# A change to a kernel

A Trainium2 kernel in raw Bass. Each change is traced through the code before it is run; then its result is given, and at the end why.

## The inputs

From the reference program:

~~~python
D_MODEL = 1024
BATCH = 1
SEQ = 512
DEPTH = 1
CHUNK = 64
HEAD_DIM = 64
RWKV_HEADS = 8
D_RWKV = RWKV_HEADS * HEAD_DIM
DECAY_LORA = 64
ICLR_LORA = 64
DECAY_SCALE = 0.606531
GN_EPS = 64e-5
ATT_HEADS = 8
D_ATT = ATT_HEADS * HEAD_DIM
IDX_HEADS = 8
IDX_DIM = 64
TOPK_MAX = 256
Q_BLOCK = 128
NORM_EPS = 1e-6
N_RWKV_COLS = 3 * D_RWKV + DECAY_LORA + ICLR_LORA + D_RWKV
N_DSA_COLS = 3 * D_ATT + D_ATT + IDX_HEADS * IDX_DIM + IDX_DIM + IDX_HEADS
N_MERGE_COLS = 2 * D_MODEL
N_IN = N_RWKV_COLS + N_DSA_COLS + N_MERGE_COLS
RWKV_SPLITS = (D_RWKV, 2 * D_RWKV, 3 * D_RWKV, 3 * D_RWKV + DECAY_LORA,
               3 * D_RWKV + DECAY_LORA + ICLR_LORA)
DSA_SPLITS = (D_ATT, 2 * D_ATT, 3 * D_ATT, 4 * D_ATT,
              4 * D_ATT + IDX_HEADS * IDX_DIM,
              4 * D_ATT + IDX_HEADS * IDX_DIM + IDX_DIM)
_first_inputs = first_inputs
_narrow_inputs = first_inputs
GRID_W = 64
CTX_LEN = 256
D_MIX = D_MODEL
CONV_CH = D_MIX // 2
CONV_WIDTH = 31
def setup_inputs(seed=0):
    out = dict(first_inputs(seed))
    for name, value in second_inputs(seed + 1).items():
        if name != "x":
            out[name + "_2"] = value
    for name, value in third_inputs(seed + 2).items():
        if name != "x":
            out[name + "_3"] = value
    return out
def setup_inputs(seed=0):
    import zlib
    import numpy as np
    out = dict(_drawn_inputs(seed))
    spreads = {}
    factors = {'q_gain': 5.89,
     'k_gain': 7.6,
     'b_mod_2': 2.92,
     'norm_mix_g_2': 8.0,
     'conv_b_2': 7.84,
     'conv_ln_g_2': 8.0,
     'conv_ln_b_2': 8.0,
     'rpb_2': 8.0,
     'norm_ffn_g_2': 6.184}
    for name, (base, spread) in spreads.items():
        noise = np.random.default_rng([zlib.crc32(name.encode()), seed]).standard_normal(out[name].shape)
        drawn = base * np.exp(spread * noise) if base else spread * noise
        out[name] = jnp.asarray(drawn.astype(out[name].dtype))
    for name, factor in factors.items():
        out[name] = (out[name] * factor).astype(out[name].dtype)
    return out
~~~

## The kernel

This version passes the check below. Parts that the changes do not touch are left out, as marked.

~~~python
from contextlib import ExitStack
import numpy as np
import concourse.bass as bass
from concourse import mybir
F32 = mybir.dt.float32
ALU = mybir.AluOpType
ACT = mybir.ActivationFunctionType
AXX = mybir.AxisListType.X
MUL, ADD, SUB, MAX, MIN = ALU.mult, ALU.add, ALU.subtract, ALU.max, ALU.min
P = 128
T = 512
D = 1024
KD = D // P
TB = T // P
L = 256
HD = 64
BIG = 1e30
BANKS = 8
# ... lines 19 to 21 left out
E_ = 16
CAP = 64
# ... lines 24 to 26 left out
        self.sem, self.total, self.base = sem, 0, 0
# ... lines 28 to 30 left out
    def at(self, n):
        return self.base + n
# ... lines 33 to 35 left out
    def __call__(self, ins, sig=None, step=1):
# ... lines 37 to 40 left out
    def after(self, sig, n):
        self.eng.wait_ge(sig.sem, sig.at(n))
# ... lines 43 to 70 left out
class Chip:
# ... lines 72 to 75 left out
        self.xT = sb("xT", [P, KD, T])
# ... lines 77 to 82 left out
        self.mod2 = sb("mod2", [P, 48, 2])
        self.sm = sb("small", [P, 192])
        self.eps = sb("eps", [P, 4])
        self.ps = ctx.enter_context(nc.psum_tensor("ps", [P, BANKS, 512], F32))
# ... lines 87 to 100 left out
    def v(self, name, i=0, n=None):
        a, w = AT[name]
        return self.vec[:, a + i:a + i + (n or 1)]
    def m(self, name):
        i = MASKS.index(name)
        return self.msk[:, i * P:(i + 1) * P]
    def m4(self, name):
        return self.m(name).unsqueeze(1).to_broadcast([P, 4, P])
    def slot(self, i, n=1, kt=None):
        a = self.W[:, i:i + n, :].rearrange("p s n -> p (s n)")
        return a.rearrange("p (k t) -> p k t", t=T)
# ... lines 112 to 128 left out
    def block_view(self, i):
        _, kt, c = self.plan[i]
        return self.ring[:, i % RING, 0:kt * c].rearrange("p (k c) -> p k c", k=kt)
    def block_wait(self, eng, i):
        eng.wait_ge(*self.arrived[i])
# ... lines 134 to 147 left out
def project(ch, nblocks, tiles, ahead=RING, extra_sync=None, vector_after=None, scalar_after=None):
    nc = ch.nc
    first = ch.used
    R = BANKS
# ... lines 152 to 164 left out
    for n, t in enumerate(tiles):
        ch.free_at[first + t[0]] = (ready.sem, ready.at(n + 1))
    with nc.Block() as block:
# ... lines 168 to 173 left out
        def _(pe):
            last = -1
            for n, t in enumerate(tiles):
                b, kind, where, src, ntok, ev = t
                i = first + b
                if b != last:
                    ch.block_wait(pe, i)
# ... lines 181 to 189 left out
                bank = ch.ps[:, n % R, :]
# ... lines 191 to 228 left out
    ch.used = first + nblocks
# ... lines 230 to 233 left out
def normalise(ch, src, dst, ntok, gain, shift, width=D):
# ... lines 235 to 318 left out
def block1_rwkv_projection(ch):
# ... lines 320 to 322 left out
    for b, (dst, first) in enumerate(outs):
        for j in range(1 if first == 12 else 4):
# ... lines 325 to 329 left out
            def part_v(v, dve, ps, sig, t8=t8, mu=mu, o=dst[:, j, :]):
                v(dve.tensor_copy(o[:, 0:1], t8[:, 0:1]))
                v(dve.scalar_tensor_tensor(o[:, 1:T], ps[:, 0:T - 1], mu, t8[:, 1:T], MUL, ADD), sig)
            tiles.append((b, "T", j * P, ch.hT, T, (part_a, part_v)))
    project(ch, 5, tiles, ahead=0)
def rwkv_prepare(ch):
# ... lines 336 to 346 left out
    ps = ch.ps
    with nc.Block() as block:
# ... lines 349 to 354 left out
        def _(dve):
# ... lines 356 to 363 left out
            for j in range(4):
                v(dve.tensor_tensor_scan(t4[:, j, :], keep, t2[:, j, :], 0.0, MUL, ADD), cum_ready)
# ... lines 366 to 371 left out
            for j in range(4):
                v(dve.tensor_scalar(t3[:, j, :], t3[:, j, :], 1.0, ch.v("k_a", j), SUB, MUL))
                v(dve.scalar_tensor_tensor(t3[:, j, :], t3[:, j, :], 1.0, kT[:, j, :], ADD, MUL))
# ... lines 375 to 423 left out
def rwkv_transpose(ch):
    nc, ps = ch.nc, ch.ps
    pairs = [(ch.slot(6), ch.slot(9)), (ch.slot(7), ch.slot(10)), (ch.slot(2), ch.slot(11)),
             (ch.slot(4), ch.rslot(7))]
    turned, copied = ch.counters("turned", "turned_copied")
    with nc.Block() as block:
        @block.tensor
        def _(pe):
            for n in range(16):
# ... lines 433 to 435 left out
                for j in range(4):
                    ins = pe.transpose(ps[:, n % 4, j * P:(j + 1) * P], src[:, j, (n % 4) * P:(n % 4 + 1) * P],
                                       ch.m("ident"))
                ins.then_inc(turned.sem, 1)
                turned.total += 1
        @block.scalar
        def _(act):
            a = Line(act, ch.S["scalar_step"])
            for n in range(16):
                a.after(turned, n + 1)
                a(act.copy(pairs[n // 4][1][:, n % 4, :], ps[:, n % 4, :]), copied)
def rwkv_within_chunks(ch):
    nc, ps = ch.nc, ch.ps
# ... lines 449 to 454 left out
    I4 = ch.m4("ident")
    products, evacuated = ch.counters("chunk_products", "chunk_evacuated")
    def head(half, b):
        h = 4 * half + b
        return h, slice(64 * (h % 2), 64 * (h % 2) + 64), h // 2
    def tok(s):
        return slice(s * P, (s + 1) * P)
    def steps(half):
        def gram(left, right):
            def f(b, s):
                h, rows, j = head(half, b)
                return left[rows, j, tok(s)], right[rows, j, tok(s)]
# ... lines 467 to 474 left out
        return [
            (gram(nT, bT), "mask", [(d, "mL16")]), (gram(bT, nT), "mask", [(xd, "mU16"), (xo, "mUoff")]),
            (gram(kdT, nT), "mask", [(lk, "mU")]),
            (mm(xd, d), "copy", d2), (mm(d, xd), "copy", xd2),
            (mm(d2, inv), "add", (inv, inv)),
            (mm(xd2, d2), "copy", d), (mm(d2, xd2), "copy", xd),
            (mm(d, inv), "add", (inv, inv)),
            (mm(xd, d), "copy", d2), (mm(d2, inv), "add", (inv, inv)),
            ("turn", "copy", xd2), (mm(xo, xd2), "copy", d2),
            (mm(d2, inv), "add", (d, inv)), (mm(d2, d), "add", (d, inv)), (mm(d2, d), "add", (d, inv)),
            (value(lk), "value", xd), ("w2", "w2", None), ("w1", "w1", None),
        ]
    with nc.Block() as block:
        @block.tensor
        def _(pe):
            n = 0
            for half in range(2):
                for left_right, how, _ in steps(half):
                    for b in range(4):
                        if n >= 4:
                            pe.wait_ge(evacuated.sem, evacuated.at(n - 3))
                        h, rows, j = head(half, b)
                        bank = ps[:, n % BANKS, :]
                        for s in range(4):
                            if left_right == "turn":
                                ins = pe.transpose(bank[:, tok(s)], inv[:, b, s, :], ch.m("ident"))
                            elif left_right == "w2":
                                ins = pe.matmul(bank[:, s * HD:(s + 1) * HD], d[:, b, s, :], xd[:, b, s, 0:HD],
                                                start=True, stop=True)
                            elif left_right == "w1":
                                ins = pe.matmul(bank[rows, tok(s)], nN[:, s, h * HD:(h + 1) * HD],
                                                d[:, b, s, :], start=True, stop=True)
                            else:
                                left, right = left_right(b, s)
                                ins = pe.matmul(bank[:, s * right.shape[-1]:(s + 1) * right.shape[-1]],
# ... lines 510 to 514 left out
        def _(dve):
            v = Line(dve, ch.S["vector_step"])
            n = 0
            for half in range(2):
                for left_right, how, out in steps(half):
                    for b in range(4):
                        h, rows, j = head(half, b)
                        v.after(products, n + 1)
                        flat = ps[:, n % BANKS, :]
                        bank = flat.rearrange("p (s t) -> p s t", t=P)
                        if how == "mask":
                            if len(out) == 2:
                                v(dve.tensor_tensor(out[0][0][:, b], bank, ch.m4(out[0][1]), MUL))
                                v(dve.tensor_tensor(inv[:, b], out[0][0][:, b], I4, ADD))
                            v(dve.tensor_tensor(out[-1][0][:, b], bank, ch.m4(out[-1][1]), MUL), evacuated)
                        elif how == "copy":
                            v(dve.tensor_copy(out[:, b], bank), evacuated)
                        elif how == "add":
                            v(dve.tensor_tensor(out[0][:, b], bank, out[1][:, b], ADD), evacuated)
                        elif how == "value":
                            v(dve.tensor_copy(xd[:, b, :, 0:HD], flat[:, 0:4 * HD].rearrange("p (s t) -> p s t", t=HD)),
                              evacuated)
                        elif how == "w2":
                            v(dve.tensor_copy(w2[:, :, h * HD:(h + 1) * HD],
                                              flat[:, 0:4 * HD].rearrange("p (s t) -> p s t", t=HD)), evacuated)
                        elif how == "w1":
                            v(dve.tensor_copy(w1T[rows, j, :], flat[rows, :]), evacuated)
                        n += 1
def rwkv_chain(ch):
    nc, ps = ch.nc, ch.ps
# ... lines 545 to 552 left out
    with nc.Block() as block:
        @block.tensor
        def _(pe):
            for c in range(7):
                s, rows = c // 2, slice(64 * (c % 2), 64 * (c % 2) + 64)
                if c > 0:
                    pe.wait_ge(s_ready.sem, s_ready.at(c + 1))
                    for j in range(4):
                        ins = pe.matmul(ps[rows, 0, j * P:(j + 1) * P], w1T[:, j, c * 64:(c + 1) * 64],
# ... lines 562 to 565 left out
                for j in range(4):
                    cols = slice(j * P, (j + 1) * P)
                    pe.matmul(ps[:, 1, cols], kN[rows, s, cols], vN[rows, s, cols], start=True, stop=False)
                    ins = pe.matmul(ps[:, 1, cols], bN[rows, s, cols], u[rows, s, cols], start=False, stop=True)
# ... lines 570 to 578 left out
        def _(dve):
            v = Line(dve, ch.S["vector_step"])
            v(dve.memset(states[0], 0.0), s_ready)
            for c in range(8):
                s, rows = c // 2, slice(64 * (c % 2), 64 * (c % 2) + 64)
                if c > 0:
                    v.after(u_sum, c)
                    v(dve.tensor_tensor(u[rows, s, :], ps[rows, 0, :], u[rows, s, :], ADD), u_ready)
                if c < 7:
                    v.after(s_sum, c + 1)
                    v(dve.tensor_tensor(tmp, ps[:, 1, :].rearrange("p (j t) -> p j t", t=P), bd, MUL))
                    v(dve.tensor_tensor(tmp, tmp, states[c], ADD))
                    v(dve.tensor_tensor(states[c + 1], tmp, end[:, :, c:c + 1].to_broadcast([P, 4, P]), MUL),
                      s_ready)
def rwkv_output(ch):
    nc, ps = ch.nc, ch.ps
# ... lines 595 to 603 left out
    with nc.Block() as block:
        @block.tensor
        def _(pe):
            for j in range(4):
                for e in range(2):
                    rows = slice(64 * e, 64 * e + 64)
                    for i, key in enumerate((bT, kdT)):
# ... lines 611 to 615 left out
                        for s in range(4):
                            cols = slice(s * P, (s + 1) * P)
                            ins = pe.matmul(ps[:, 2 * e + i, cols], key[rows, j, cols], rdT[rows, j, cols],
# ... lines 619 to 624 left out
                bank = 4 + j % 2
                for c in range(8):
                    pe.matmul(ps[:, bank, c * 64:(c + 1) * 64], states[c][:, j, :], rdT[:, j, c * 64:(c + 1) * 64],
                              start=c == 0, stop=False, skip_group_check=True)
                for e in range(2):
                    rows, hc = slice(64 * e, 64 * e + 64), slice((2 * j + e) * HD, (2 * j + e + 1) * HD)
                    for s in range(4):
                        cols = slice(s * P, (s + 1) * P)
                        pe.matmul(ps[rows, bank, cols], u[:, s, hc], mb[2 * e][:, s, :], start=False, stop=False,
                                  skip_group_check=True)
                        ins = pe.matmul(ps[rows, bank, cols], vN[:, s, hc], mb[2 * e + 1][:, s, :],
# ... lines 636 to 649 left out
        def _(dve):
# ... lines 651 to 657 left out
            for j in range(4):
                v.after(sums, j + 1)
                v(dve.scalar_tensor_tensor(cen[:, j, :], ps[:, j, :], -1.0 / HD, yT[:, j, :], MUL, ADD), cen_out)
# ... lines 661 to 663 left out
            for j in range(4):
                v(dve.tensor_scalar(cen[:, j, :], cen[:, j, :], ch.v("gn_w", j), ch.v("gn_b", j), MUL, ADD))
            v(dve.tensor_tensor(cen, cen, bonus, ADD))
# ... lines 667 to 669 left out
        def _(act):
            a = Line(act, ch.S["scalar_step"])
            for j in range(4):
                a.after(y_sum, j + 1)
                a(act.copy(yT[:, j, :], ps[:, 4 + j % 2, :]), y_out)
# ... lines 675 to 681 left out
def head_norm(ch, tiles, mask, width, eps_col=0):
    nc, ps = ch.nc, ch.ps
# ... lines 684 to 718 left out
def attention(ch, units, scale, sinks=False, sync_body=None):
    nc, ps = ch.nc, ch.ps
# ... lines 721 to 724 left out
    scores, softened, taken_max, expd, normed, turned, copied, summed, taken = ch.counters(
# ... lines 726 to 732 left out
    with nc.Block() as block:
# ... lines 734 to 738 left out
        def _(pe):
            for i in range(N + 3):
                if i < N:
# ... lines 742 to 744 left out
                    for k, c0 in u["keys"]:
                        n = k.shape[-1] if len(k.shape) == 2 else k.shape[-1] * k.shape[-2]
                        bank, off = 2 * (i % 2) + c0 // 512, c0 % 512
                        ins = pe.matmul(ps[:, bank, off:off + n], u["q"], k, start=True, stop=True)
                    ins.then_inc(scores.sem, 1)
                    scores.total += 1
                if 2 <= i < N + 2:
# ... lines 752 to 755 left out
                    for t in range(u["cols"] // P):
                        ins = pe.transpose(ps[:, 4 + t // 4, (t % 4) * P:(t % 4 + 1) * P],
                                           S[(i - 2) % 3][:, t * P:(t + 1) * P], ch.m("ident"))
                    ins.then_inc(turned.sem, 1)
                    turned.total += 1
                if i >= 3:
# ... lines 762 to 766 left out
                    for t, val in enumerate(vs):
                        ins = pe.matmul(ps[u["rows"], 6 + gi % 2, u["col"]:u["col"] + P], val,
# ... lines 769 to 772 left out
        def _(dve):
            v = Line(dve, ch.S["vector_step"])
            for i in range(N + 5):
                if i < N:
# ... lines 777 to 779 left out
                    if i >= 3:
                        v.after(turned, i - 2)
# ... lines 782 to 784 left out
                    for n, (b, c0, w) in enumerate(u["biases"]):
                        v(dve.scalar_tensor_tensor(s[:, c0:c0 + w], both[:, c0:c0 + w], scale, b, MUL, ADD),
# ... lines 787 to 795 left out
                if 1 <= i < N + 1:
                    u, stat = units[i - 1], st[:, (i - 1) % 4, :]
                    v.after(expd, i)
                    if sinks:
                        v(dve.tensor_tensor(stat[:, 2:3], stat[:, 2:3], stat[:, 4:5], ADD))
# ... lines 801 to 807 left out
        def _(act):
            a = Line(act, ch.S["scalar_step"])
            for i in range(N + 2):
# ... lines 811 to 816 left out
                if i >= 2:
                    u = units[i - 2]
                    a.after(turned, i - 1)
# ... lines 820 to 822 left out
                    a(act.copy(pT[(i - 2) % 2][:, 0:u["cols"]], both[:, 0:u["cols"]]), copied)
# ... lines 824 to 838 left out
def dsa_scores(ch):
    nc, ps = ch.nc, ch.ps
# ... lines 841 to 843 left out
    dots, relus, added = ch.counters("index_dots", "index_relus", "index_added")
    units = [(s, h) for s in range(1, 4) for h in range(8)]
    with nc.Block() as block:
        @block.tensor
        def _(pe):
            for i, (s, h) in enumerate(units):
                if i >= 4:
                    pe.wait_ge(relus.sem, relus.at(i - 3))
                rows, n = slice(64 * (h % 2), 64 * (h % 2) + 64), P * (s + 1)
                pe.matmul(ps[:, i % 4, 0:n], iq[rows, h // 2, s * P:(s + 1) * P], ik[rows, 0, 0:n],
# ... lines 854 to 856 left out
        def _(act):
            a = Line(act, ch.S["scalar_step"])
            for i, (s, h) in enumerate(units):
                a.after(dots, i + 1)
                if i >= 4:
                    a.after(added, i - 3)
# ... lines 863 to 865 left out
        def _(dve):
            v = Line(dve, ch.S["vector_step"])
            for i, (s, h) in enumerate(units):
# ... lines 869 to 871 left out
                if h == 0:
                    v(dve.tensor_scalar(score[:, s, 0:n], rel[:, i % 4, 0:n], w, None, MUL), added)
                else:
                    v(dve.scalar_tensor_tensor(score[:, s, 0:n], rel[:, i % 4, 0:n], w, score[:, s, 0:n], MUL, ADD),
                      added)
def dsa_select(ch):
    score, bias = ch.slot(8), ch.slot(7)
    best = ch.sm[:, 152:160]
    def run(v, dve):
        v(dve.tensor_copy(bias[:, 0, 0:P], ch.m("adm")))
        for s in range(1, 4):
            n = P * (s + 1)
            row = score[:, s, 0:n]
            v(dve.tensor_tensor(row[:, n - P:n], row[:, n - P:n], ch.m("adm"), ADD))
# ... lines 886 to 890 left out
def dsa_attention(ch):
    q, k, v, gate, bias, out = (ch.slot(0), ch.slot(1), ch.slot(3), ch.slot(4), ch.slot(7), ch.slot(11))
    units = []
    for h in range(8):
        rows, j = slice(64 * (h % 2), 64 * (h % 2) + 64), h // 2
        for s in range(4):
# ... lines 897 to 899 left out
            units.append(dict(
                q=q[rows, j, s * P:(s + 1) * P], keys=[(k[rows, j, 0:n], 0)],
                biases=[(bias[:, s, 0:n], 0, n)], plain=[], cols=n,
                values=[v[:, t, h * HD:(h + 1) * HD] for t in range(s + 1)],
                rows=rows, col=s * P, close=close if h % 2 == 1 and s == 3 else None))
    attention(ch, units, HD ** -0.5)
def block1(ch):
# ... lines 907 to 911 left out
    normalise(ch, ch.xT, ch.hT, T, gain, shift)
# ... lines 913 to 934 left out
    for b in range(2):
        for j in range(4):
            def part(v, dve, ps, sig, n=4 * b + j):
                v(dve.tensor_tensor(tmp[:, n % 4, :], ps, gb[:, n, :], MUL), sig)
                v(dve.tensor_tensor(merged[:, n, :], merged[:, n, :], tmp[:, n % 4, :], ADD))
# ... lines 940 to 942 left out
    for b in range(2):
        for j in range(4):
            def part(v, dve, ps, sig, n=4 * b + j):
                v(dve.scalar_tensor_tensor(ch.xT[:, n, :], ps, ch.mod1[:, 16 + n:17 + n], ch.xT[:, n, :], MUL, ADD), sig)
# ... lines 947 to 955 left out
def block2_modulation(ch):
    src = ch.sm[:, 8:24].rearrange("p (k c) -> p k c", c=2)
    tiles = [modulation_tile(ch, b, src, 2, ch.mod2[:, 4 * b:4 * b + 4, :], ch.v("b_mod_2", 4 * b, 4))
             for b in range(12)]
    project(ch, 12, tiles)
def block2_gains(ch):
    with ch.nc.Block() as block:
        @block.vector
        def _(dve):
            v = Line(dve, ch.S["vector_step"])
            for o, j, c, g in ((24, 8, 0, "norm_mix_g_2"), (32, 8, 1, "norm_mix_g_2"), (40, 32, 0, "norm_ffn_g_2")):
                v(dve.scalar_tensor_tensor(ch.sm[:, o:o + 8], ch.mod2[:, j:j + 8, c], 1.0, ch.v(g, 0, 8), ADD, MUL))
def conv_taps(ch, vpad, y):
    def run(v, dve):
        for j in range(4):
            for w in range(31):
                src, tap = vpad[:, j, w:w + T], ch.v("conv_w_2", 4 * w + j)
                if w == 0:
                    v(dve.tensor_scalar(y[:, j, :], src, tap, ch.v("conv_b_2", j), MUL, ADD))
                else:
                    v(dve.scalar_tensor_tensor(y[:, j, :], src, tap, y[:, j, :], MUL, ADD))
    return run
def conv_norm(ch, y):
    nc, ps = ch.nc, ch.ps
# ... lines 980 to 1015 left out
def neighbourhood_attention(ch):
# ... lines 1017 to 1030 left out
    for h in range(8):
        rows, j = slice(64 * (h % 2), 64 * (h % 2) + 64), h // 2
        def prepare(line, dve, h=h):
            line.after(loaded, 16 * (h + 1))
            t = tab[h % 2].rearrange("p (r c) -> p r c", c=64)
            line(dve.tensor_tensor(t, t, ch.m("win")[:, 0:64].unsqueeze(1).to_broadcast([P, 14, 64]), ADD))
        for s in range(4):
            def close(line, dve, ps, sig, j=j):
                line(dve.tensor_copy(out[:, j, :], ps), sig)
            units.append(dict(
                q=q[rows, j, s * P:(s + 1) * P], keys=[(k[rows, j, 0:512], 0), (k[rows, j, 512:768], 512)],
                biases=[(tab[h % 2][:, (6 - 2 * s) * 64:(6 - 2 * s) * 64 + 512], 0, 512)], plain=[(512, 256)],
                cols=768, values=[v[:, t, h * HD:(h + 1) * HD] for t in range(6)],
                rows=rows, col=s * P, close=close if h % 2 == 1 and s == 3 else None,
                prepare=prepare if s == 0 else None))
    attention(ch, units, HD ** -0.5, sync_body=load)
def block2_mixer(ch):
# ... lines 1048 to 1056 left out
    normalise(ch, ctxT, hcT, L, [ch.sm[:, 32 + i:33 + i] for i in range(8)], [ch.mod2[:, i, 1:2] for i in range(8)])
    normalise(ch, ch.xT, ch.hT, T, [ch.sm[:, 24 + i:25 + i] for i in range(8)], [ch.mod2[:, i, 0:1] for i in range(8)])
# ... lines 1059 to 1069 left out
        def part_a(a, act, ps, sig, j=j):
            a(act.activation(sig_g[:, j, :], ps, ACT.Sigmoid), sig)
        def part_v(v_, dve, ps, sig, j=j):
# ... lines 1073 to 1079 left out
    project(ch, 5, tiles, vector_after=conv_taps(ch, vpad, y))
# ... lines 1081 to 1083 left out
    for b in range(2):
        for j in range(4):
            def part(v_, dve, ps, sig, n=4 * b + j):
                v_(dve.scalar_tensor_tensor(ch.xT[:, n, :], ps, ch.mod2[:, 16 + n, 0:1], ch.xT[:, n, :], MUL, ADD), sig)
            tiles.append((b, "T", j * P, ch.slot(7, 2), T, (None, part)))
    project(ch, 2, tiles)
def route(ch):
    nc, ps = ch.nc, ch.ps
    wr = ch.slot(2).rearrange("p a t -> p (a t)")[:, 0:128].rearrange("p (k e) -> p k e", e=E_)
    hN = ch.slot(0, 2).rearrange("p a t -> p (a t)").rearrange("p (s d) -> p s d", d=D)
    aff, place = (ch.slot(3)[:, i, 0:64].rearrange("p (s e) -> p s e", e=E_) for i in (0, 1))
    row, sel, pos = (ch.slot(4)[0:E_, i, :] for i in (0, 1, 2))
    best = ch.sm[0:E_, 152:160]
    st = ch.sm[:, 96:104].rearrange("p (i s) -> p i s", s=4)
    aux, turned, copied, steps, expd = ch.counters("aux_loaded", "route_turned", "route_copied", "route_steps",
                                                  "route_exp")
    with nc.Block() as block:
# ... lines 1101 to 1105 left out
        def _(pe):
            pe.wait_ge(aux.sem, aux.at(16))
            for s in range(4):
                for k in range(KD):
                    ins = pe.matmul(ps[:, 0, s * E_:(s + 1) * E_], ch.hT[:, k, s * P:(s + 1) * P], wr[:, k, :],
                                    start=k == 0, stop=k == KD - 1)
            ins.then_inc(turned.sem, 1)
            for n in range(8):
                if n >= 4:
                    pe.wait_ge(copied.sem, copied.at(n - 3))
                for j in range(4):
                    k, s = 4 * (n % 2) + j, n // 2
                    ins = pe.transpose(ps[:, 1 + n % 4, j * P:(j + 1) * P], ch.hT[:, k, s * P:(s + 1) * P], ch.m("ident"))
                ins.then_inc(turned.sem, 1)
            pe.wait_ge(steps.sem, steps.at(1))
            for s in range(4):
                ins = pe.transpose(ps[0:E_, 5, s * P:(s + 1) * P], aff[:, s, :], ch.m("ident"))
            ins.then_inc(turned.sem, 1)
            pe.wait_ge(steps.sem, steps.at(2))
            for s in range(4):
                ins = pe.transpose(ps[:, 6, s * E_:(s + 1) * E_], pos[:, s * P:(s + 1) * P], ch.m("ident")[0:E_, 0:E_])
            ins.then_inc(turned.sem, 1)
            turned.total += 11
        @block.scalar
        def _(act):
            a = Line(act, ch.S["scalar_step"])
            a.after(expd, 1)
            a(act.activation(aff, aff, ACT.Exp), expd)
            for n in range(8):
                a.after(turned, n + 2)
                a(act.copy(hN[:, n // 2, (n % 2) * 512:(n % 2 + 1) * 512], ps[:, 1 + n % 4, :]), copied)
        @block.vector
        def _(dve):
            v = Line(dve, ch.S["vector_step"])
            v.after(turned, 1)
            logits = ps[:, 0, 0:64].rearrange("p (s e) -> p s e", e=E_)
            wide = st[:, 0, :].unsqueeze(2).to_broadcast([P, 4, E_])
            v(dve.tensor_reduce(st[:, 0, :], logits, AXX, MAX))
            v(dve.tensor_tensor(aff, logits, wide, SUB), expd)
            v.after(expd, 2)
            v(dve.tensor_reduce(st[:, 0, :], aff, AXX, ADD))
            v(dve.reciprocal(st[:, 0, :], st[:, 0, :]))
            v(dve.tensor_tensor(aff, aff, wide, MUL), steps)
            v.after(turned, 10)
            v(dve.tensor_copy(row, ps[0:E_, 5, :]))
            for _ in range(CAP // 8):
                v(dve.max(best, row))
                v(dve.match_replace(row, best, row, -1.0))
            v(dve.tensor_scalar(sel, row, 0.0, None, ALU.is_lt))
            v(dve.tensor_tensor_scan(pos, ch.eps[0:E_, 3:4].to_broadcast([E_, T]), sel, 0.0, MUL, ADD))
            v(dve.tensor_tensor(pos, pos, sel, MUL), steps)
            v.after(turned, 11)
            v(dve.tensor_copy(place, ps[:, 6, 0:64].rearrange("p (s e) -> p s e", e=E_)))
def experts(ch):
    nc, ps = ch.nc, ch.ps
    hN = ch.slot(0, 2).rearrange("p a t -> p (a t)").rearrange("p (s d) -> p s d", d=D)
# ... lines 1162 to 1168 stand in the diff
    hidT = ch.slot(7)[:, 0:2, :].rearrange("p a (i q c) -> p a i q c", q=2, c=CAP)
    y = ch.slot(7)[:, 2, :]
    iota = ch.m("iota")
    first = ch.used
    (oh_ready, gathered, xs_ready, gate_up, silus, hid_ready, turned, hidT_ready, down, y_ready,
     pw_ready, pw_turned, pwT_ready, scattered, added) = ch.counters(
        "onehot_ready", "gathered", "xs_ready", "gate_up_done", "silus", "hidden_ready", "hidden_turned",
        "hiddenT_ready", "down_done", "y_ready", "scatter_ready", "scatter_turned", "scatterT_ready", "scattered",
        "residual_added")
    for e in range(E_):
        for i in range(8):
            ch.free_at[first + 12 * e + i] = (gate_up.sem, gate_up.at(4 * e + i // 2 + 1))
        for i in range(4):
            ch.free_at[first + 12 * e + 8 + i] = (down.sem, down.at(4 * e + i + 1))
    with nc.Block() as block:
        @block.sync
        def _(sp):
# ... lines 1186 to 1196 stand in the diff
                                        start=s == 0, stop=s == 3)
# ... lines 1198 to 1231 stand in the diff
                            ins = pe.matmul(ps[64 * q:64 * q + 64, 7, :], hidT[:, f // 8, f % 4, (f // 4) % 2, :],
# ... lines 1233 to 1283 stand in the diff
    block2_gains(ch)
    block2_mixer(ch)
    normalise(ch, ch.xT, ch.hT, T, [ch.sm[:, 40 + i:41 + i] for i in range(8)], [ch.mod2[:, 24 + i, 0:1] for i in range(8)])
    route(ch)
    experts(ch)
    normalise(ch, ch.xT, ch.xT, T, [ch.v("norm_final_g_2", i) for i in range(8)], None)
def block2_plan(A):
    out = blocks(A["w_mod_2"], 0, 6144) + blocks(A["w_in_2"], 0, 2560) + blocks(A["w_out_2"], 0, 1024)
    for e in range(E_):
        g, u = blocks(A["w_gate_2"][e], 0, FE), blocks(A["w_up_2"][e], 0, FE)
        out += g[0:2] + u[0:2] + g[2:4] + u[2:4]
        for i in range(4):
            w = A["w_down_2"][e, i * 512:(i + 1) * 512, :].rearrange("(k p) c -> p k c", p=P)
            out.append(([(w, 0, D)], 4, D))
    return out
def even_gating(ch):
    nc, ps = ch.nc, ch.ps
    u, z = ch.slot(0, 2), ch.slot(4, 2)
    v = ch.slot(2, 2).rearrange("p a t -> p (a t)").rearrange("p (s d) -> p s d", d=D)
    c = ch.slot(6, 2).rearrange("p a t -> p (a t)")
    gain, shift, bs, ws = c[:, 0:D], c[:, D:2 * D], c[:, 2 * D:2 * D + 512], c[:, 2 * D + 512:3 * D]
    tmp = ch.slot(8)
    stats = ch.sm[:, 0:48].rearrange("p (s i c) -> p s i c", s=4, c=6)
    mv = ch.sm[:, 48:56].rearrange("p (s c) -> p s c", c=2)
    loaded, var_ready, root, normed, mixed = ch.counters("aux_loaded", "var_ready", "ln_root", "ln_normed", "mixed")
    with nc.Block() as block:
        @block.sync
        def _(sp):
            sp.dma_start(c[:, 0:3 * D], ch.A["gmlp"]).then_inc(loaded.sem, 16)
            loaded.total += 16
        @block.vector
        def _(dve):
            line = Line(dve, ch.S["vector_step"])
            for s in range(4):
                for i in range(2):
                    line(dve.bn_stats(stats[:, s, i, :], v[:, s, i * 512:(i + 1) * 512]))
                line(dve.bn_aggr(mv[:, s, :], stats[:, s].rearrange("p i c -> p (i c)")),
# ... lines 1321 to 1324 left out
            for s in range(4):
                line(dve.tensor_scalar(v[:, s, :], v[:, s, :], mv[:, s, 0:1], mv[:, s, 1:2], SUB, MUL))
                line(dve.tensor_tensor(v[:, s, :], v[:, s, :], gain, MUL))
                line(dve.tensor_tensor(v[:, s, :], v[:, s, :], shift, ADD), normed)
            for k in range(8):
# ... lines 1330 to 1333 left out
                line(dve.tensor_tensor(t.rearrange("p (s t) -> p s t", t=P),
                                       ps[:, k, :].rearrange("p (s t) -> p s t", t=P), b, ADD))
# ... lines 1336 to 1353 left out
def window_attention(ch):
# ... lines 1355 to 1364 left out
    for h in range(8):
        g = h // 4
        def prepare(line, dve, h=h):
            if h == 0:
                line.after(loaded, 16)
            line(dve.scalar_tensor_tensor(bias[h % 2], dist, -2.0 ** -(h + 1), mask, MUL, ADD))
        for s in range(4):
# ... lines 1372 to 1375 left out
            units.append(dict(
                q=q[:, h, s * P:(s + 1) * P], keys=[(k[:, g, t0 * P:t1 * P], 0)],
                biases=[(bias[h % 2][:, c0:c0 + n], 0, n)], plain=[], cols=n,
                values=[v[:, t, g * P:(g + 1) * P] for t in range(t0, t1)], rows=slice(0, P), col=s * P,
                close=close if s == 3 else None, prepare=prepare if s == 0 else None, sink=ch.v("attn_sink_3", h)))
    attention(ch, units, P ** -0.5, sinks=True, sync_body=load)
def add_to_stream(ch, source, per, nblocks):
    tiles = []
    for b in range(nblocks):
        for j in range(per):
            def part(v, dve, ps, sig, n=per * b + j):
                v(dve.tensor_tensor(ch.xT[:, n, :], ps, ch.xT[:, n, :], ADD), sig)
            tiles.append((b, "T", j * P, source, T, (None, part)))
    project(ch, nblocks, tiles)
def even_layer(ch):
    normalise(ch, ch.xT, ch.hT, T, [ch.v("norm_g_even_3", i) for i in range(8)], None)
# ... lines 1392 to 1427 left out
def odd_project(ch, G):
# ... lines 1429 to 1433 left out
    for d, dst in ((0, F), (1, B)):
        for j in range(4):
# ... lines 1436 to 1439 left out
            def part_v(v, dve, ps, sig, o=dst[:, j, :], k=kd[d][:, j, :], lb=lb, om=om):
                v(dve.tensor_scalar(o, o, om, lb, MUL, ADD))
                v(dve.tensor_scalar(k, o, -1.0, 1.0, MUL, ADD), sig)
# ... lines 1443 to 1448 left out
    def scans(v, dve, ps, sig):
        v(dve.memset(keep, 1.0))
        v(dve.memset(keep.rearrange("p (c t) -> p c t", t=64)[:, :, 0:1], 0.0))
        for j in range(4):
            v(dve.tensor_tensor_scan(F[:, j, :], keep, F[:, j, :], 0.0, MUL, ADD))
        for j in range(4):
            v(dve.tensor_tensor_scan(B[:, j, ::-1], keep, B[:, j, ::-1], 0.0, MUL, ADD), sig if j == 3 else None)
    def exps(a, act, ps, sig):
# ... lines 1457 to 1460 left out
        a(act.copy(I[:, 0, :], ps), sig)
# ... lines 1462 to 1477 left out
def odd_recurrence(ch, G):
    nc, ps = ch.nc, ch.ps
# ... lines 1480 to 1488 left out
    turned, natural, kv, stepped, grams, masked, summed, squared, sums, rooted, done = ch.counters(
        "end_keys_turned", "end_keys_natural", "kv_products", "states_stepped", "odd_grams", "odd_masked",
        "odd_summed", "odd_squared", "odd_sums", "odd_rooted", "odd_heads_done")
    with nc.Block() as block:
        @block.tensor
        def _(pe):
            for d in range(2):
                for s in range(4):
                    for h in range(4):
                        ins = pe.transpose(ps[:, 4 * d + s, h * P:(h + 1) * P], ed[d][:, h, s * P:(s + 1) * P],
                                           ch.m("ident"))
                ins.then_inc(turned.sem, 1)
                turned.total += 1
            def gram(h):
# ... lines 1503 to 1505 left out
                for d in range(2):
                    for s in range(4):
                        cols = slice(s * P, (s + 1) * P)
# ... lines 1509 to 1511 left out
            def output(h):
# ... lines 1513 to 1515 left out
                bank = 4 + h % 2
                for s in range(4):
                    pe.matmul(ps[:, bank, s * P:(s + 1) * P], I[:, s, h * P:(h + 1) * P], aT[h % 2][:, s, :],
                              start=s == 0, stop=False, skip_group_check=True)
                for c in range(8):
                    cols = slice(c * 64, (c + 1) * 64)
                    for d in range(2):
                        if (c > 0) if d == 0 else (c < 7):
                            ins = pe.matmul(ps[:, bank, cols], state(d, c)[:, h, :], qd[d][:, h, cols], start=False,
# ... lines 1525 to 1531 left out
            for i in range(7):
                for d in range(2):
                    c = i if d == 0 else 7 - i
                    s, rows = c // 2, slice(64 * (c % 2), 64 * (c % 2) + 64)
# ... lines 1536 to 1539 left out
                    for h in range(4):
                        cols = slice(h * P, (h + 1) * P)
                        ins = pe.matmul(ps[:, d, cols], ed[d][rows, s, cols], I[rows, s, cols], start=True, stop=True)
# ... lines 1543 to 1558 left out
        def _(dve):
            v = Line(dve, ch.S["vector_step"])
            def mask(h):
# ... lines 1562 to 1567 left out
                v(dve.tensor_tensor(aT[h % 2], aT[h % 2], b[1], ADD), masked)
# ... lines 1569 to 1574 left out
            for i in range(7):
                for d in range(2):
# ... lines 1577 to 1582 left out
                    else:
                        v(dve.tensor_tensor(new, state(d, c), end[d][:, :, c:c + 1].to_broadcast([P, 4, P]), MUL))
                        v(dve.tensor_tensor(new, new, got, ADD), stepped)
# ... lines 1586 to 1593 left out
        def _(act):
            a = Line(act, ch.S["scalar_step"])
            for d in range(2):
                a.after(turned, d + 1)
                for s in range(4):
                    a(act.copy(ed[d][:, s, :], ps[:, 4 * d + s, :]), natural)
# ... lines 1600 to 1604 left out
def odd_layer(ch):
    normalise(ch, ch.xT, ch.hT, T, [ch.v("norm_g_odd_3", i) for i in range(8)], None)
# ... lines 1607 to 1611 left out
def block3(ch):
    even_layer(ch)
    odd_layer(ch)
    normalise(ch, ch.xT, ch.xT, T, [ch.v("final_norm_g_3", i) for i in range(8)], None)
# ... lines 1616 to 1626 left out
        ch = Chip(nc, ctx, A, plan(A))
# ... lines 1628 to 1633 left out
def write_out(ch, out):
    done = ch.counter("output_written")
    with ch.nc.Block() as block:
        @block.sync
        def _(sp):
            sp.dma_start(out.rearrange("(k p) t -> p k t", p=P), ch.xT[:, :, :]).then_inc(done.sem, 16)
# ... lines 1640 to 1643 left out
def laid_out(inputs):
# ... lines 1645 to 1654 left out
    arrays["xT"] = np.ascontiguousarray(np.asarray(inputs["x"])[0].T)
# ... lines 1656 to 1668 left out
    rows = [np.broadcast_to(np.asarray(inputs[n]).reshape(1, -1), (P, np.asarray(inputs[n]).size))
            for n in ("gmlp_ln_g_3", "gmlp_ln_b_3", "gmlp_b_s_3")]
    mixers = np.asarray(inputs["gmlp_w_s_3"])[0].transpose(2, 0, 1).reshape(P, 512)
    arrays["gmlp"] = np.ascontiguousarray(np.concatenate(rows + [mixers], 1))
# ... lines 1673 to 1685 left out
~~~

## The check

Each version is built for the chip and then run in the instruction-level simulator with its race detector on. The run must end, and the outputs must be finite and agree with the reference within bounds. A version can fail by a data race, a semaphore race, a deadlock, NaN or inf, wrong values, a read of memory that it has not written, or a refusal by the build. The simulator fills memory that was never written with NaN and refuses most reads of bytes that still belong to an earlier tile.

## Change 1, to the kernel above

~~~diff
--- before.py
+++ after.py
@@ -1162,7 +1162,7 @@
     aff, place = (ch.slot(3)[:, i, 0:64].rearrange("p (s e) -> p s e", e=E_) for i in (0, 1))
     oh = ch.slot(4)[:, 0, 0:256].rearrange("p (s c) -> p s c", c=CAP)
     pw = ch.slot(4)[:, 1, :].rearrange("p (s c) -> p s c", c=P)
-    pwT = ch.slot(4)[:, 2, :]
+    pwT = ch.slot(4)[:, 2, :], ch.slot(4)[:, 3, :]
     xs = ch.slot(5)[:, 0, :].rearrange("p (k c) -> p k c", c=CAP)
     sil = ch.slot(6)[:, 0:2, :]
     hid = ch.slot(6)[:, 2:4, :]
@@ -1186,11 +1186,10 @@
             ch.stream(sp, first + 12 * E_ + RING)
         @block.tensor
         def _(pe):
-            for e in range(E_):
-                b0 = first + 12 * e
+            def gather(e):
                 pe.wait_ge(oh_ready.sem, oh_ready.at(e + 1))
                 if e > 0:
-                    pe.wait_ge(added.sem, added.at(8 * e))
+                    pe.wait_ge(xs_ready.sem, xs_ready.at(e))
                 for k in range(KD):
                     for s in range(4):
                         ins = pe.matmul(ps[:, 0, k * CAP:(k + 1) * CAP], hN[:, s, k * P:(k + 1) * P], oh[:, s, :],
@@ -1198,34 +1197,69 @@
                 ins.then_inc(gathered.sem, 1)
                 gathered.total += 1
                 pe.wait_ge(pw_ready.sem, pw_ready.at(e + 1))
+                if e > 1:
+                    pe.wait_ge(added.sem, added.at(8 * (e - 1)))
+                elif e == 1:
+                    pe.wait_ge(pwT_ready.sem, pwT_ready.at(1))
                 for s in range(4):
                     ins = pe.transpose(ps[:, 5, s * P:(s + 1) * P], pw[:, s, :], ch.m("ident"))
                 ins.then_inc(pw_turned.sem, 1)
                 pw_turned.total += 1
+            def gate_and_up(e, n):
+                b0 = first + 12 * e + 2 * n
+                w = [ch.block_view(b0 + q) for q in range(2)]
+                ch.block_wait(pe, b0)
+                ch.block_wait(pe, b0 + 1)
+                if e > 0:
+                    pe.wait_ge(hid_ready.sem, hid_ready.at(2 * e - 1 + n // 2))
+                for k in range(KD):
+                    for q in range(2):
+                        ins = pe.matmul(ps[64 * q:64 * q + 64, 1 + n, :], xs[:, k, :], w[q][:, k, :],
+                                        start=k == 0, stop=k == KD - 1)
+                ins.then_inc(gate_up.sem, 1)
+                gate_up.total += 1
+            def scatter(e):
+                pe.wait_ge(y_ready.sem, y_ready.at(e + 1))
+                for n in range(8):
+                    q, bank = n // 4, 5 + n % 2
+                    if n < 2:
+                        pe.wait_ge(hidT_ready.sem, hidT_ready.at(2 * e + 2))
+                    else:
+                        pe.wait_ge(added.sem, added.at(8 * e + n - 1))
+                    rows = slice(64 * q, 64 * q + 64)
+                    pe.matmul(ps[:, bank, :], y[rows, (n % 4) * P:(n % 4 + 1) * P], pwT[e % 2][rows, :], start=True,
+                              stop=True).then_inc(scattered.sem, 1)
+                    scattered.total += 1
+            gather(0)
+            for e in range(E_):
                 pe.wait_ge(xs_ready.sem, xs_ready.at(e + 1))
-                for n in range(4):
-                    w = [ch.block_view(b0 + 2 * n + q) for q in range(2)]
-                    ch.block_wait(pe, b0 + 2 * n)
-                    ch.block_wait(pe, b0 + 2 * n + 1)
-                    for k in range(KD):
-                        for q in range(2):
-                            ins = pe.matmul(ps[64 * q:64 * q + 64, 1 + n, :], xs[:, k, :], w[q][:, k, :],
-                                            start=k == 0, stop=k == KD - 1)
-                    ins.then_inc(gate_up.sem, 1)
-                    gate_up.total += 1
-                for p in range(2):
-                    pe.wait_ge(hid_ready.sem, hid_ready.at(2 * e + p + 1))
-                    if p == 0:
-                        pe.wait_ge(pwT_ready.sem, pwT_ready.at(e + 1))
-                    for i in range(4):
-                        ins = pe.transpose(ps[:, 5 + p, i * P:(i + 1) * P], hid[:, p, i * P:(i + 1) * P], ch.m("ident"))
-                    ins.then_inc(turned.sem, 1)
-                    turned.total += 1
+                gate_and_up(e, 0)
+                gate_and_up(e, 1)
+                if e > 0:
+                    scatter(e - 1)
+                gate_and_up(e, 2)
+                gate_and_up(e, 3)
+                if e > 0:
+                    pe.wait_ge(added.sem, added.at(8 * e))
+                pe.wait_ge(hid_ready.sem, hid_ready.at(2 * e + 1))
                 for i in range(4):
-                    w = ch.block_view(b0 + 8 + i)
-                    ch.block_wait(pe, b0 + 8 + i)
-                    if i == 0:
-                        pe.wait_ge(hidT_ready.sem, hidT_ready.at(2 * e + 2))
+                    ins = pe.transpose(ps[:, 6, i * P:(i + 1) * P], hid[:, 0, i * P:(i + 1) * P], ch.m("ident"))
+                ins.then_inc(turned.sem, 1)
+                if e + 1 < E_:
+                    gather(e + 1)
+                pe.wait_ge(hid_ready.sem, hid_ready.at(2 * e + 2))
+                pe.wait_ge(pwT_ready.sem, pwT_ready.at(min(e + 2, E_)))
+                for i in range(4):
+                    ins = pe.transpose(ps[:, 5, i * P:(i + 1) * P], hid[:, 1, i * P:(i + 1) * P], ch.m("ident"))
+                ins.then_inc(turned.sem, 1)
+                turned.total += 2
+                if e > 0:
+                    pe.wait_ge(y_ready.sem, y_ready.at(e))
+                for i in range(4):
+                    w = ch.block_view(first + 12 * e + 8 + i)
+                    ch.block_wait(pe, first + 12 * e + 8 + i)
+                    if i % 2 == 0:
+                        pe.wait_ge(hidT_ready.sem, hidT_ready.at(2 * e + 1 + i // 2))
                     for t in range(4):
                         f = 4 * i + t
                         for q in range(2):
@@ -1233,51 +1267,62 @@
                                             w[:, t, q * 512:(q + 1) * 512], start=f == 0, stop=f == 15)
                     ins.then_inc(down.sem, 1)
                     down.total += 1
-                pe.wait_ge(y_ready.sem, y_ready.at(e + 1))
-                for n in range(8):
-                    q, bank = n // 4, (0, 6)[n % 2]
-                    if n >= 2:
-                        pe.wait_ge(added.sem, added.at(8 * e + n - 1))
-                    rows = slice(64 * q, 64 * q + 64)
-                    pe.matmul(ps[:, bank, :], y[rows, (n % 4) * P:(n % 4 + 1) * P], pwT[rows, :], start=True,
-                              stop=True).then_inc(scattered.sem, 1)
-                    scattered.total += 1
+            scatter(E_ - 1)
         @block.scalar
         def _(act):
             a = Line(act, ch.S["scalar_step"])
-            for e in range(E_):
+            def gathered_parts(e):
                 a.after(gathered, e + 1)
                 a(act.copy(xs, ps[:, 0, :].rearrange("p (k c) -> p k c", c=CAP)), xs_ready)
                 a.after(pw_turned, e + 1)
-                a(act.copy(pwT, ps[:, 5, :]), pwT_ready)
+                a(act.copy(pwT[e % 2], ps[:, 5, :]), pwT_ready)
+            gathered_parts(0)
+            for e in range(E_):
                 for p in range(2):
                     a.after(gate_up, 4 * e + 2 * p + 1)
-                    if p == 0 and e > 0:
-                        a.after(hid_ready, 2 * e)
+                    if e > 0:
+                        a.after(hid_ready, 2 * e - 1 + p)
                     a(act.activation(sil[:, p, :], ps[:, 1 + 2 * p, :], ACT.Silu), silus)
-                for p in range(2):
-                    a.after(turned, 2 * e + p + 1)
-                    a(act.copy(hidT[:, p], ps[:, 5 + p, :].rearrange("p (i q c) -> p i q c", q=2, c=CAP)), hidT_ready)
+                a.after(turned, 2 * e + 1)
+                a(act.copy(hidT[:, 0], ps[:, 6, :].rearrange("p (i q c) -> p i q c", q=2, c=CAP)), hidT_ready)
+                if e + 1 < E_:
+                    gathered_parts(e + 1)
+                a.after(turned, 2 * e + 2)
+                a(act.copy(hidT[:, 1], ps[:, 5, :].rearrange("p (i q c) -> p i q c", q=2, c=CAP)), hidT_ready)
         @block.vector
         def _(dve):
             v = Line(dve, ch.S["vector_step"])
-            for e in range(E_):
+            def selectors(e):
+                if e > 0:
+                    v.after(pw_turned, e)
                 for s in range(4):
                     v(dve.tensor_scalar(oh[:, s, :], iota[:, 0:CAP], place[:, s, e:e + 1], None, ALU.is_equal),
                       oh_ready if s == 3 else None)
                 for s in range(4):
                     v(dve.tensor_scalar(pw[:, s, :], iota, place[:, s, e:e + 1], aff[:, s, e:e + 1], ALU.is_equal, MUL),
                       pw_ready if s == 3 else None)
-                for p in range(2):
-                    v.after(gate_up, 4 * e + 2 * p + 2)
-                    v.after(silus, 2 * e + p + 1)
-                    v(dve.tensor_tensor(hid[:, p, :], sil[:, p, :], ps[:, 2 + 2 * p, :], MUL), hid_ready)
+            def hidden(e, p):
+                v.after(gate_up, 4 * e + 2 * p + 2)
+                v.after(silus, 2 * e + p + 1)
+                if e > 0:
+                    v.after(turned, 2 * e - 1 + p)
+                v(dve.tensor_tensor(hid[:, p, :], sil[:, p, :], ps[:, 2 + 2 * p, :], MUL), hid_ready)
+            def add(e):
+                for n in range(8):
+                    v.after(scattered, 8 * e + n + 1)
+                    v(dve.scalar_tensor_tensor(ch.xT[:, n, :], ps[:, 5 + n % 2, :], ch.mod2[:, 40 + n, 0:1],
+                                               ch.xT[:, n, :], MUL, ADD), added)
+            selectors(0)
+            for e in range(E_):
+                hidden(e, 0)
+                if e > 0:
+                    add(e - 1)
+                if e + 1 < E_:
+                    selectors(e + 1)
+                hidden(e, 1)
                 v.after(down, 4 * e + 4)
                 v(dve.tensor_copy(y, ps[:, 7, :]), y_ready)
-                for n in range(8):
-                    v.after(scattered, 8 * e + n + 1)
-                    v(dve.scalar_tensor_tensor(ch.xT[:, n, :], ps[:, (0, 6)[n % 2], :], ch.mod2[:, 40 + n, 0:1],
-                                               ch.xT[:, n, :], MUL, ADD), added)
+            add(E_ - 1)
     ch.used = first + 12 * E_
 def block2(ch):
     block2_modulation(ch)
~~~

### Trace

1. The diff in order.
 - `pwT` becomes two rows, `slot(4)[:, 2, :]` and `[:, 3, :]`.
 - PE `gather(e)`: bank 0 into `gathered`, bank 5 into `pw_turned`, with new waits on `xs_ready`, `added` and `pwT_ready`.
 - PE `gate_and_up(e, n)`: banks 1 to 4, with a new wait on `hid_ready`.
 - PE `scatter(e)`: banks 5 and 6 instead of 0 and 6, issued one expert late.
 - PE loop: hid half 0 is turned through bank 6, half 1 through bank 5, with `gather(e + 1)` between; `down` in bank 7 gains a `y_ready` wait and split `hidT_ready` waits.
 - ACT: `gathered_parts(e + 1)` sits between the two `hidT` copies; the `sil` waits change.
 - DVE: `selectors`, `hidden`, `add` are reordered, with `add(e - 1)` between `hidden(e, 0)` and `selectors(e + 1)`.

2. Storage of the second `pwT`. `slot` views have rows of T=512, and `hid = ch.slot(6)[:, 2:4, :]` shows that row 3 exists. Slot 4 holds `oh` in row 0, `pw` in row 1 and `pwT` in row 2. `place`/`aff` are in slot 3, `xs` in slot 5, `y` in slot 7. No printed user holds row 3, and ACT writes it in `gathered_parts(1)` before `scatter(1)` reads it. It is the same size as row 2, and the growth is zero.

3. Startup. DVE `selectors(0)` brings `oh_ready` and `pw_ready` to 1. PE gathers in bank 0 (`gathered` 1) and turns in bank 5 (`pw_turned` 1). ACT makes `xs_ready` 1 and `pwT_ready` 1. PE runs gate/up in banks 1 to 4, `gate_up` 4. ACT needs `gate_up` 1 and 3 for the silus; DVE `hidden(0, 0)` needs `gate_up` 2 and `silus` 1, giving `hid_ready` 1. PE turns half 0 in bank 6, `turned` 1. DVE `selectors(1)` needs `pw_turned` 1, already there, so `oh_ready` 2 arrives and PE `gather(1)` goes on. Its bank 0 waits for `xs_ready` 1, its bank 5 for `pwT_ready` 1. ACT copies `hidT[:, 0]`, then meets `gathered` 2 and `pw_turned` 2, giving `pwT_ready` 2. PE waits for `hid_ready` 2, which DVE gives right after `selectors(1)`, and `pwT_ready` 2, then turns half 1, `turned` 2. `down` reaches 4 and `y_ready` becomes 1. No cycle on the first trip.

4. A middle trip, e=5. Can late scattering lock DVE and PE? PE: `xs_ready` 6 came in trip 4. `gate_and_up(5, 0)` and `(5, 1)` need `hid_ready` 9, then `scatter(4)` needs `y_ready` 5 and `hidT_ready` 10, both from trip 4. From n=2 on it needs `added` 33 and up. DVE comes to `add(4)` after `hidden(5, 0)`, which asks for `gate_up` 22, `silus` 11, `turned` 9. PE issued `gate_up` 22 before the scatter, and ACT needs only `gate_up` 21 and `hid_ready` 9. So `added` reaches 40. `gate_and_up(5, 2)` and `(5, 3)` need `hid_ready` 10; PE then passes `added` 40 and `hid_ready` 11. `gather(6)` needs `oh_ready` 7 from `selectors(6)`, which waits for `pw_turned` 6, given in trip 4. `hidden(5, 1)` needs `turned` 10, also old. All advance.

5. Last trip, e=15. No gather is made; `pwT_ready.at(min(17, 16))` is 16, produced by `gathered_parts(15)` in trip 14. ACT and DVE skip their `e + 1` parts alike. `scatter(15)` asks for `y_ready` 16 and `hidT_ready` 32; `add(15)` follows on DVE, ending with `scattered` and `added` 128. Totals are `turned` 32, `gate_up` 64, `down` 64, as before. The `free_at` thresholds and the order in which blocks are used are unchanged, so the ring stream meets the same counts.

6. Bank reuse, taken as whole banks since the skill's PSUM page makes a collision of any two engines in one bank and quadrant. Banks 1 and 2: `hid_ready` 2e-1 is `hidden(e-1, 0)`, whose own wait on `silus` covers ACT's read of bank 1. Banks 3 and 4: n=2 and 3 give 2e, which is `hidden(e-1, 1)`. Bank 0: `xs_ready.at(e)`. Bank 7: `y_ready.at(e)`.

7. Bank 5 changes owner most. `pw` transposes for e+1 follow `added.at(8 * e)`, the end of `add(e-1)`; for e+1=1 there was only ACT's first copy, covered by `pwT_ready` 1. Hid half 1 follows `pwT_ready` e+2. Scatter n=0 follows `hidT_ready` 2e+2, so ACT has left both bank 5 and bank 6. Scatter n has `added` 8e+n-1, meaning add n-2, the previous use of that bank. This also separates n=2 on rows 0 to 63 from n=4 on rows 64 to 127 in bank 5, different row tiles. Bank 6 for the next half 0 follows `added` 8e. Closed.

8. SBUF reuse. `oh` and `pw`: `pw_turned` e follows the earlier gather's matmuls, and the TensorE page states that matmuls complete in program order. `xs` is overwritten after `gathered` e+2, issued behind gate/up(e). `sil[p]` waits for `hid_ready` 2e-1+p, exactly `hidden(e-1, p)`. `hid[p]` waits for `turned` 2e-1+p, exactly the turn of (e-1, p). `hidT[:, 0]` is overwritten after `turned` 2e+1, behind `down(e-1)` on PE. `pwT[(e+1) % 2]` is overwritten after `pw_turned` e+2, behind `scatter(e-1)`, its last reader. `y` is overwritten after `down` 4e+4, also behind `scatter(e-1)`.

9. Is `down` early on `hidT`? It reads `hidT[:, f // 8]` with f=4i+t: i=0,1 read half 0 under `hidT_ready` 2e+1; i=2,3 read half 1 under 2e+2. ACT writes half 0 first. The accumulation over f=0..15 in bank 7 has no other matmul in that bank between; q=0 and q=1 lie in different quadrants. Gate/up keeps the same quadrant separation.

10. Values and semaphores. `add` reads bank `5 + n % 2`, as `scatter` writes; parity `e % 2` agrees in `gathered_parts` and `scatter`. Each counter is incremented by one engine only. `Line` is partly left out; the new DVE chains touch distinct or repeated buffers in calls of the same form, and block 1 already reads `tmp` right after a call carrying `sig`.

11. The riskiest new access is the half-1 transpose into bank 5 between ACT's copy of `pwT` and the later scatter; `pwT_ready.at(min(e + 2, E_))` and `hidT_ready.at(2 * e + 2)` close it. No fault was met in any step, so the forecast is a pass, with the small remainder for the unprinted `Line` and stream code.

Verdict before the run: it passes the check (chance of passing: 93 in 100).

### Result

The version passed the check.

## Why change 1 passed

A near version deadlocked:

~~~text
DeadlockException: Deadlock detected!
simulate(): machine quiescent with 15 timeline(s) still parked — deadlock:
  Core 0: PE waits for DVE, DVE waits for PE.
  Core 0: PE is stuck at I-9137 (Matmult, kernel.py:1203): residual_added (Sem181) is 0 and must be >= 8. DVE I-12309 (TensorScalarPtr, kernel.py:1311) would add 1, but comes 5 instructions after I-12301, where DVE is stuck; 127 more instructions would add to it.
  Core 0: DVE is stuck at I-12301 (TensorCopy, kernel.py:1322): down_done (Sem175) is 0 and must be >= 4. PE I-9156 (Matmult, kernel.py:1264) would add 1, but comes 17 instructions after I-9137, where PE is stuck; 63 more instructions would add to it.
[cut]
~~~

From that version to this one:

~~~diff
--- before.py
+++ after.py
@@ -1198,6 +1198,8 @@
                 gathered.total += 1
                 pe.wait_ge(pw_ready.sem, pw_ready.at(e + 1))
-                if e > 0:
-                    pe.wait_ge(added.sem, added.at(8 * e))
+                if e > 1:
+                    pe.wait_ge(added.sem, added.at(8 * (e - 1)))
+                elif e == 1:
+                    pe.wait_ge(pwT_ready.sem, pwT_ready.at(1))
                 for s in range(4):
                     ins = pe.transpose(ps[:, 5, s * P:(s + 1) * P], pw[:, s, :], ch.m("ident"))
~~~

The easiest place to break is bank 5 in `gather(e)`, which now runs one expert ahead. Trip 0 issues `gather(1)` before the matmuls of `down(0)`. DVE issues `add(0)` only in trip 1, after the trip-0 copy into `y`, which needs `down` at 4.

The near version made `gather(1)` wait for `added.at(8)`. The message shows the resulting cycle: PE stands at the bank-5 transpose with `residual_added` 0 of 8, and DVE stands at the `y` copy with `down_done` 0 of 4. The increment that each needs comes later in the other engine's order.

The passing lines ask for `pwT_ready.at(1)` at e=1, which ACT gives without any `down`. For e>1 they ask for `added.at(8 * (e - 1))`, completed by `add(e-2)`, which DVE issues in the trip that gathers e, before its `y` copy. The smaller count still protects the bank. When `gather(e)` turns `pw`, the last scatter issued into bank 5 is that of expert e-2, and at e=1 the only previous users of the bank within `experts` are the first `pw` turn and ACT's copy of it.

The deciding rule comes from the code and the message: an in-order queue must not wait for an increment that depends on its own later instructions.

The trace in hindsight. The forecast was right. Step 3 decided it: it runs trip 0 through `gather(1)` with bank 5 held only by `pwT_ready` 1, and reaches `down` 4 and `y_ready` 1. Steps 4 and 7 carry it on, with `added` 40 in trip 5 and `added.at(8 * e)` for the turn of e+1. Recounted, these and the final totals 128, 64, 64 and 32 agree with the code. Step 11 names the half-1 transpose as the riskiest access, a different point of the same bank. Step 10 rests partly on `Line`, whose body is left out, and step 5 names the ring stream without its code. The pass settles both doubts for the simulator only; a chip run is not run.

To carry over. When work for the next iteration is moved ahead of the current one's tail on an in-order queue, recount each wait it carries: the increment must not depend on an instruction the same queue issues later, and the smaller count must still cover the last reader of the bank.
